# A change to a kernel

A Trainium2 kernel in raw Bass. Each change is traced through the code before it is run; then its result is given, and at the end why.

## The inputs

From the reference program:

~~~python
D_MODEL = 1024
BATCH = 1
SEQ = 256
DEPTH = 2
MLA_HEADS = 8
MLA_NOPE = 64
MLA_ROPE = 32
MLA_V = 64
MLA_QK = MLA_NOPE + MLA_ROPE
MLA_Q_RANK = 256
MLA_KV_RANK = 128
ROPE_THETA = 10000.0
Q_BLOCK = 128
MOBA_HEADS = 8
MOBA_HEAD_DIM = 64
MOBA_W = MOBA_HEADS * MOBA_HEAD_DIM
MOBA_BLOCK = 256
MOBA_TOPK = 3
MOBA_Q_CHUNK = 16
S5_GROUP = 16
S5_GROUPS = D_MODEL // S5_GROUP
S5_STATE = 64
S5_CHUNK = 128
DT_MIN = 1e-3
DT_MAX = 1e-1
D_FF = 4 * D_MODEL
EPS = 1e-6
N_EVEN = (DEPTH + 1) // 2
N_ODD = DEPTH // 2
IN_SIZES = [MLA_Q_RANK, MLA_KV_RANK, MLA_ROPE, MOBA_W, MOBA_W, MOBA_W]
IN_COLS = sum(IN_SIZES)
IN_SPLITS = [int(v) for v in np.cumsum(IN_SIZES)[:-1]]
MIX_WIDTH = MLA_HEADS * MLA_V + MOBA_W
DEPTH_2 = 1
D_MIX = D_MODEL
CONV_CH = D_MIX // 2
CONV_GROUPS = 8
CONV_K = 3
N_HEADS = 8
N_KV_HEADS = 2
HEAD_DIM = 64
ATTN_WIDTH = N_HEADS * HEAD_DIM
KV_WIDTH = N_KV_HEADS * HEAD_DIM
IN_WIDTH = 3 * CONV_CH + ATTN_WIDTH + 2 * KV_WIDTH
WINDOW = 128
BLOCK = 128
def setup_inputs(seed=0):
    out = dict(first_inputs(seed))
    for name, value in second_inputs(seed + 1).items():
        if name != "x":
            out[name + "_2"] = value
    return out
def setup_inputs(seed=0):
    import zlib
    import numpy as np
    out = dict(_drawn_inputs(seed))
    spreads = {}
    factors = {'mix_norm_g': 5.642,
     'g_cq': 8.0,
     'g_ckv': 8.0,
     'g_qn_mla': 8.0,
     'g_kn_mla': 8.0,
     'g_qn_moba': 8.0,
     'g_kn_moba': 8.0,
     'lam_re': 64.0,
     'lam_im': 30.368,
     'log_dt': 34.544,
     'b_re': 40.392,
     'b_im': 41.152,
     'c_re': 42.0,
     'c_im': 40.736,
     'b_ada_2': 3.953,
     'norm1_g_2': 2.674,
     'q_norm_g_2': 8.0,
     'k_norm_g_2': 8.0,
     'sinks_2': 200.0,
     'rel_bias_2': 11.591,
     'conv_out_g_2': 102.439,
     'attn_out_g_2': 100.492,
     'norm2_g_2': 30.16,
     'ffn_norm_g': 4.872,
     'peer_wq_2': 3.788,
     'peer_keys_2': 3.868,
     'peer_u_2': 4.853,
     'peer_v_2': 3.876}
    for name, (base, spread) in spreads.items():
        noise = np.random.default_rng([zlib.crc32(name.encode()), seed]).standard_normal(out[name].shape)
        drawn = base * np.exp(spread * noise) if base else spread * noise
        out[name] = jnp.asarray(drawn.astype(out[name].dtype))
    for name, factor in factors.items():
        out[name] = (out[name] * factor).astype(out[name].dtype)
    return out
~~~

## The kernel

This version passes the check below. Parts that the changes do not touch are left out, as marked.

~~~python
import math
from contextlib import ExitStack
import concourse.bass as bass
from concourse import mybir
import numpy as np
ALU = mybir.AluOpType
ACT = mybir.ActivationFunctionType
AX = mybir.AxisListType
F32 = mybir.dt.float32
F32R = mybir.dt.float32r
U32 = mybir.dt.uint32
I32 = mybir.dt.int32
NEG = -1.0e30
EPS = 1e-6
UNIT = 1024
NRAW = 4
CUT = 512
NHL = 4
AHEAD = 3
NGA = 84
OFF_X = 0
OFF_RING = 32768
OFF_XR = OFF_RING + NRAW * UNIT
OFF_GB = OFF_XR + 2048
OFF_HN = OFF_GB + 2048
OFF_SM = OFF_HN + 2048
def small_layout():
    cols = [("ident", 128), ("cmask", 128), ("iota", 128), ("bones", 128), ("ones", 128),
            ("cos", 32), ("sin", 32), ("hpar", 2), ("iota16", 16),
            ("mixg", 16), ("ffng", 16), ("n1g", 8), ("n2g", 8), ("gcq", 2), ("gckv", 1),
            ("gqmla", 1), ("gkmla", 1), ("gqmoba", 1), ("gkmoba", 1), ("qng", 1), ("kng", 1),
            ("c", 8), ("bada", 32), ("convw", 12), ("convg", 4), ("attng", 4), ("dskip", 8),
# ... lines 33 to 38 left out
SML, SMN = small_layout()
OFF_ST = OFF_SM + SMN
NST = 420
OFF_SCR = OFF_ST + NST
WORDS = OFF_SCR + 512
class Line:
    def __init__(self, eng, sem):
        self.eng, self.sem, self.n, self.todo, self.seen = eng, sem, 0, [], {}
        self.prev = None
    def wait(self, *after):
        for tok in after:
            if tok is None:
                continue
            if isinstance(tok, list):
                self.wait(*tok)
                continue
            sem, val = tok
            if self.seen.get(id(sem), 0) < val:
                self.seen[id(sem)] = val
                self.todo.append(lambda s=sem, v=val: self.eng.wait_ge(s, v))
    def __call__(self, fn, *after, inc=True):
        self.wait(*after)
        if inc:
            self.n += 1
            self.todo.append(lambda: fn(self.eng).then_inc(self.sem, 1))
            self.prev = (self.sem, self.n)
            return self.prev
        self.todo.append(lambda: fn(self.eng))
        return None
    def dma(self, fn, sem, *after):
        self.wait(*after)
        self.todo.append(lambda: fn(self.eng).then_inc(sem, 16))
# ... lines 71 to 77 stand in the diff
        hth = ctx.enter_context(nc.sbuf_tensor("act_hi", [128, 2048], F32R))
        htl = ctx.enter_context(nc.sbuf_tensor("act_lo", [128, 2048], F32R))
        wh = ctx.enter_context(nc.sbuf_tensor("w_hi", [128, NHL * CUT], F32R))
        wl = ctx.enter_context(nc.sbuf_tensor("w_lo", [128, NHL * CUT], F32R))
        ps = [ctx.enter_context(nc.psum_tensor(f"ps{i}", [128, 512], F32)) for i in range(8)]
        sem = lambda n: ctx.enter_context(nc.semaphore(n))
        P = Line(nc.tensor, sem("pe_done"))
        D = Line(nc.vector, sem("dve_done"))
        A = Line(nc.scalar, sem("act_done"))
        G = Line(nc.gpsimd, sem("pool_done"))
        ring_sem = [sem(f"ring{i}") for i in range(NRAW)]
        in_sem = sem("inputs")
# ... lines 90 to 95 stand in the diff
            for d in dims:
                n *= d
            ap = ar[p0:p1, off:off + n]
            if len(dims) == 2:
                ap = ap.rearrange("p (a b) -> p a b", a=dims[0])
            elif len(dims) == 3:
                ap = ap.rearrange("p (a b c) -> p a b c", a=dims[0], b=dims[1])
            return ap
        def sm(name, p1=128):
            o, n = SML[name]
            return ar[0:p1, OFF_SM + o:OFF_SM + o + n]
        def B(ap, shape):
            return ap.to_broadcast(list(shape))
        def bank(i, *dims, off=0):
            n = 1
            for d in dims:
                n *= d
            ap = ps[i][:, off:off + n]
            if len(dims) == 2:
                ap = ap.rearrange("p (a b) -> p a b", a=dims[0])
            elif len(dims) == 3:
                ap = ap.rearrange("p (a b c) -> p a b c", a=dims[0], b=dims[1])
            return ap
        fr = [[] for _ in range(8)]
        st_at = [0]
        def stat(n):
            assert st_at[0] + n <= NST - 32
            o = OFF_ST + st_at[0]
            st_at[0] += n
            return o
        plan = []
        for j, n in enumerate((512, 512, 512, 416)):
            plan += [("w_in", T[f"w_in{j}"][u], 2 * n, 2) for u in range(4)]
        plan += [("w_o", T["w_o"][u], UNIT, 2) for u in range(8)]
        for layer in range(2):
            ff = [("w_ff1", T["w_ff1"][layer, u], UNIT, 2) for u in range(32)]
            ff += [("w_ff2", T["w_ff2"][layer, u], UNIT, 2) for u in range(32)]
            plan += ff
            if layer == 0:
                plan += [("w_glu", T["w_glu"][u], UNIT, 2) for u in range(16)]
        plan += [("w_qkv", T["w_qkv0"][u], UNIT, 2) for u in range(4)]
        plan += [("w_qkv", T["w_qkv1"][u], 512, 2) for u in range(4)]
        plan += [("w_conv", T["w_conv"][u], UNIT, 2) for u in range(12)]
        plan += [("w_out", T["w_out"][u], UNIT, 2) for u in range(8)]
        plan += [("peer_wq", T["peer_wq"][u], UNIT, 2) for u in range(16)]
        plan += [("keys", T["keys"][u], UNIT, 0) for u in range(2)]
        plan += [("peer_u", T["peer_u"][u], UNIT, 2) for u in range(128)]
        plan += [("peer_v", T["peer_v"][u], UNIT, 2) for u in range(128)]
        raw_free = {}
        cuts = [(i, c) for i, x in enumerate(plan) for c in range(x[3])]
        hl_ready, hl_free = {}, {}
        at = dict(plan=0, made=0, taken=0)
        def raw(i):
            o = OFF_RING + (i % NRAW) * UNIT
            return ar[:, o:o + plan[i][2]], (ring_sem[i % NRAW], 16 * (i // NRAW + 1))
        def cut_weights(n):
# ... lines 152 to 156 left out
            free = hl_free.get(n - NHL)
            hi, lo = wh[:, o:o + w], wl[:, o:o + w]
            A(act(hi, src, ACT.Copy), landed, free)
            D(tt(lo, src, hi.bitcast(F32), ALU.subtract), A.prev, free)
            raw_free[i] = [D.prev]
            hl_ready[n] = [A.prev, D.prev]
        def take(name):
# ... lines 164 to 169 left out
            while at["made"] <= min(n + AHEAD, len(cuts) - 1):
# ... lines 171 to 181 left out
        def mms(lst, after=()):
            tok = None
            for k, (o, l, r, s, e) in enumerate(lst):
                tok = P(lambda eng, o=o, l=l, r=r, s=s, e=e: eng.matmul(o, l, r, start=s, stop=e),
                        *(after if k == 0 else ()), inc=(k == len(lst) - 1))
            return tok
        def p3(o, l, r, s, e):
            return [(o, l[0], r[0], s, False), (o, l[0], r[1], False, False), (o, l[1], r[0], False, e)]
        def tps(lst, after=()):
            tok = None
            for k, (o, i, idn) in enumerate(lst):
                tok = P(lambda eng, o=o, i=i, idn=idn: eng.transpose(o, i, idn),
                        *(after if k == 0 else ()), inc=(k == len(lst) - 1))
            return tok
        ident = sm("ident")
        xr = V(OFF_XR, 2, 1024)
        HH = hth[:, :].rearrange("p (a b) -> p a b", a=8)
        HL = htl[:, :].rearrange("p (a b) -> p a b", a=8)
# ... lines 200 to 205 left out
        def tt(o, a, b, op):
            return lambda e: e.tensor_tensor(o, a, b, op)
        def ts(o, a, s1, s2, op0, op1=None):
            if op1 is None:
# ... lines 210 to 213 left out
        def act(o, a, f, **k):
            return lambda e: e.activation(o, a, f, **k)
        def cp(o, a):
            return lambda e: e.tensor_copy(o, a)
        def rstd(ss, n, dst, *after):
            D(ts(dst, ss, 1.0 / n, EPS, ALU.mult, ALU.add), *after)
# ... lines 220 to 242 stand in the diff
                tp = tps([(bank(bk, 4, 128)[:, k, :], hn[:, t, (4 * b + k) * 128:(4 * b + k + 1) * 128], ident)
# ... lines 244 to 250 stand in the diff
                g = gain[:, 4 * b:4 * b + 4]
                D(tt(dst, bank(bk, 4, 128), B(g.unsqueeze(2), [128, 4, 128]), ALU.mult), norm_tp[n], free)
                fr[bk] = [D.prev]
                if shift is not None:
                    h = shift[:, 4 * b:4 * b + 4]
                    D(tt(dst, dst, B(h.unsqueeze(2), [128, 4, 128]), ALU.add), D.prev)
                if cut:
                    A(act(HH[sl], dst, ACT.Copy), D.prev, free)
                    his.append(A.prev)
                    toks.append(A.prev)
                    if n > 0:
                        low(n - 1)
                else:
# ... lines 264 to 269 stand in the diff
            for _ in gen:
                pass
            return P.prev
        def weave(main, side):
            for _ in main:
                next(side, None)
        def lin_tok_steps(name, n, lhs, ready, done, b0=0):
            bks = (b0, b0 + 1)
            ready_of = ready if callable(ready) else lambda k: ready
            for k in range(8):
                h, l, ok, no = take(name)
                lst = []
                for t in range(2):
                    lst += p3(bank(bks[t], n), [x[:, k, t * 128:(t + 1) * 128] for x in lhs], (h, l), k == 0, k == 7)
                tk = mms(lst, [ok, ready_of(k)] + ([fr[bks[0]], fr[bks[1]]] if k == 0 else []))
                hl_free[no] = tk
                if k < 7:
                    yield
            for t in range(2):
                done(t, bks[t], tk)
            yield
        def lin_T(name, bk, half, ready, free=()):
            for _ in lin_T_steps(name, bk, half, ready, free):
                pass
            return P.prev
        def lin_T_steps(name, bk, half, ready, free=()):
            for c in range(2):
                h, l, ok, no = take(name)
                h, l = [x.rearrange("p (k n) -> p k n", k=4) for x in (h, l)]
                lst = []
                for kk in range(4):
# ... lines 301 to 319 stand in the diff
        pj_tok = {}
        def block(j, b0):
            n = (512, 512, 512, 416)[j]
            def done(t, bk, tk):
# ... lines 324 to 330 stand in the diff
            so = stat(4)
            s4 = ar[:, so:so + 4]
            for t in range(2):
                A(act(V(SC + 768, 256), proj[:, t, 0:256], ACT.Square, accum_out=s4[:, t:t + 1]), pj_tok[0], A.prev)
# ... lines 335 to 338 left out
            A(act(s4, s4, ACT.Sqrt), D.prev)
# ... lines 340 to 348 left out
            gc = ar[:, OFF_SM + SML["gcq"][0]:OFF_SM + SML["gcq"][0] + 3]
# ... lines 350 to 354 left out
            for t in range(2):
                D(tt(cT[:, :, t * 128:(t + 1) * 128], bank(4 + t, 4, 128)[:, 0:3, :], B(gc.unsqueeze(2), [128, 3, 128]),
# ... lines 357 to 359 left out
        for _ in block(0, 0):
            pass
        side = c_norms()
        weave(block(1, 2), side)
        for _ in side:
            pass
        qm = V(QM, 2, 768)
        kv = V(KV, 2, 1024)
        for k in range(2):
            src = V(RANK + 768 * k, 768)
            tk = mms([(bank(2 + 2 * t + hf, 384), cT[:, k, t * 128:(t + 1) * 128], src[:, 384 * hf:384 * hf + 384],
# ... lines 371 to 379 left out
        for hf in range(2):
            tk = mms([(bank(6 * t + hf, 512), cT[:, 2, t * 128:(t + 1) * 128], src[:, 512 * hf:512 * hf + 512],
# ... lines 382 to 386 left out
        cosv = sm("cos").rearrange("p (t a d) -> p t a d", t=2, a=1)
        sinv = sm("sin").rearrange("p (t a d) -> p t a d", t=2, a=1)
        rtmp = [V(SC + 2048 + 256 * m, 2, 8, 16) for m in range(4)]
        def rope(src, dst, nh, *after):
            c, s = B(cosv, [128, 2, nh, 16]), B(sinv, [128, 2, nh, 16])
            x1, x2 = src[:, :, :, 0:16], src[:, :, :, 16:32]
            m = [r[:, :, 0:nh, :] for r in rtmp]
            D(tt(m[0], x1, c, ALU.mult), *after)
            D(tt(m[1], x2, s, ALU.mult))
            D(tt(m[2], x1, s, ALU.mult))
            D(tt(m[3], x2, c, ALU.mult))
            D(tt(dst[:, :, :, 0:16], m[0], m[1], ALU.subtract), D.prev)
            return D(tt(dst[:, :, :, 16:32], m[2], m[3], ALU.add), D.prev)
# ... lines 400 to 402 left out
        def scale_heads(src, n, d, got, key, *after):
            so = stat(n)
            r = ar[:, so:so + n]
# ... lines 406 to 412 left out
            A(act(r, r, ACT.Sqrt), D.prev)
# ... lines 414 to 416 left out
            got[key] = D(tt(src, src, B(r.unsqueeze(2), [128, n, d]), ALU.mult), D.prev)
        sq_free = [None]
        def heads_T(src, nh, d, t, dst, gain, ready, got, key):
            held = None
            for b in range((nh + 3) // 4):
# ... lines 422 to 424 left out
                tk = tps([(ps[bk][0:d, k * 128:(k + 1) * 128], src[:, (4 * b + k) * d:(4 * b + k + 1) * d], ident)
                          for k in range(m)], [ready, fr[bk]])
# ... lines 427 to 437 left out
        def mla_prep():
            rope(kr4, kr4, 1, pj_tok[0], c_r[0])
            r = D.prev
            for t in range(2):
                A(act(kf4[:, t, :, 64:96], B(kr4[:, t, :, :], [128, 8, 32]), ACT.Copy), r)
# ... lines 443 to 451 left out
            for t in range(2):
                yield from heads_T(V(KF + 768 * t, 768), 8, 96, t, kt1, sm("gkmla", 96), prep["k1"], prep, "kt1")
            for t in range(2):
                yield from heads_T(V(QM + 768 * t, 768), 8, 96, t, qt1, sm("gqmla", 96), prep["q1"], prep, "qt1")
        def moba_prep():
            for which, dst, g in ((1, kt2, "gkmoba"), (0, qt2, "gqmoba")):
                for t in range(2):
# ... lines 459 to 461 left out
                    yield from heads_T(src, 8, 64, t, dst, sm(g, 64), prep[which, t], prep, "t2")
        def attention(units, ready):
            n = len(units)
            base = ATT_ST
            tok = [dict() for _ in units]
# ... lines 467 to 471 left out
            def scores(u):
                c = units[u]
                bk = u % 2
                tok[u]["s"] = mms([(bank(bk, 2, c["K"])[:, h, :], c["q"][h], c["k"][h], True, True) for h in range(2)],
                                  [ready(u), fr[bk]])
            def mask(u):
# ... lines 478 to 482 left out
                if c["bias"] is not None:
                    D(tt(sv, sp, c["bias"], ALU.add), tok[u]["s"], war)
                elif K == 128:
                    D(tt(sv, sp, B(sm("cmask").unsqueeze(1), [128, 2, 128]), ALU.add), tok[u]["s"], war)
                else:
                    D(tt(sv[:, :, 128:256], sp[:, :, 128:256], B(sm("cmask").unsqueeze(1), [128, 2, 128]), ALU.add),
# ... lines 489 to 493 left out
                if c["sink"] is not None:
# ... lines 495 to 498 left out
            def exps(u):
# ... lines 500 to 503 left out
                if units[u]["sink"] is not None:
                    A(act(SE[:, u, :], SE[:, u, :], ACT.Exp), tok[u]["m"])
                tok[u]["e"] = A.prev
            def norm(u):
                sv, dn = sbuf(u), DN[:, u, :]
                if units[u]["sink"] is not None:
# ... lines 510 to 528 left out
            def values(u):
# ... lines 530 to 533 left out
                tok[u]["o"] = mms([(ps[bk][64 * h:64 * h + 64, 0:128], c["v"][h][kb], pt[:, h * nk + kb, :],
                                    kb == 0, kb == nk - 1) for h in range(2) for kb in range(nk)],
                                  [tok[u]["pt"], fr[bk]])
            def out_copy(u):
# ... lines 538 to 543 stand in the diff
                    if 0 <= step - k < n:
                        stages[k](step - k)
# ... lines 546 to 551 stand in the diff
        for fam in range(2):
            qt, kt, d = ((qt1, kt1, 96), (qt2, kt2, 64))[fam]
            for hp in range(4):
                for t in range(2):
# ... lines 556 to 564 left out
        def att_ready(u):
            if u < 8:
                return [prep["kt1"], prep["qt1"], kv_r, got_in]
            return [prep["t2"], pj_tok[3], got_in]
        def mixer0():
            moba = moba_prep()
            steps = attention(units, att_ready)
            for step in range(8):
                next(steps)
                for _ in range(3):
                    next(moba, None)
                yield
            for _ in moba:
                pass
            yield from steps
        side = mla_prep()
        weave(block(2, 6), side)
        weave(block(3, 6), side)
        for _ in side:
            pass
        heads_banks[0] = (6, 7)
        for _ in mixer0():
# ... lines 587 to 593 stand in the diff
                    if gate is None:
                        D(tt(xs, bank(bk, 512), xs, ALU.add), tk)
                    else:
                        tmp = V(OFF_HN + 512 * t, 512)
# ... lines 598 to 609 stand in the diff
        ct2 = ar[:, CO + 8:CO + 16]
        MT = OFF_ST + NST - 32
        modT = V(MT, 4, 8)
        gb = V(OFF_GB, 2, 1024)
        def ada_setup():
            A(act(ct2, sm("c"), ACT.Exp, scale=-1.0), got_in)
            D(ts(ct2, ct2, 1.0, None, ALU.add), A.prev)
            D(lambda e: e.reciprocal(ct2, ct2), D.prev)
            D(tt(cond, ct2, sm("c"), ALU.mult), D.prev)
# ... lines 619 to 624 left out
        def ada_fetch(n, *after):
            if n < ada_at["stop"]:
                A.dma(lambda e, n=n: e.dma_start(ada_slot(n), T["w_ada"][n]), ada_sem[n % 4], ada_used.get(n - 4),
# ... lines 628 to 652 left out
        def ada_use():
            if ada_at["pending"] is None:
                return
            n, acc, tok = ada_at["pending"]
            ada_at["pending"] = None
            part, j = n // 4, n % 4
# ... lines 659 to 665 stand in the diff
                          for m in range(2)], [tok, fr[7]])
                b0 = OFF_SM + SML["bada"][0] + 8 * row + 2 * j
                D(tt(modT[:, row, 2 * j:2 * j + 2], ps[7][:, 0:2], ar[:, b0:b0 + 2], ALU.add), tk)
            fr[7] = [D.prev]
# ... lines 670 to 677 left out
        def down(name, units, src_of, ready_of, ada=False):
            nxt = None
            for q in range(4):
                hq_free[q] = P.prev
            nxt = cut_pair(src_of(0), 0, ready_of(0))
            for j in range(units // 2):
                (hi, lo), ok2 = nxt
                for m in range(2):
                    for hf in range(2):
                        h, l, ok, no = take(name)
                        lst = []
                        for t in range(2):
                            lst += p3(bank(2 + 2 * t + hf, 512), [x[:, m, t * 128:(t + 1) * 128] for x in (hi, lo)],
                                      (h, l), j == 0 and m == 0, j == units // 2 - 1 and m == 1)
                        tk = mms(lst, [ok, ok2] + (fr[2] + fr[3] + fr[4] + fr[5] if j == 0 and m == 0 else []))
                        hl_free[no] = tk
# ... lines 694 to 700 left out
        def ffn(layer, x_ready, war, ada=False, side=None):
            hr = norm_T(sm("ffng")[:, 8 * layer:8 * layer + 8], x_ready, 0)
            if ada:
                hn_free[0] = P.prev
                ada_part(ada, hn_free[0])
            aT = V(0, 32, 256)
            done = {}
            for j in range(16):
                bk = j % 2
                for m in range(2):
                    tk = lin_T("w_ff1", bk, m, hr, fr[bk] if m == 0 else ())
# ... lines 712 to 714 left out
                    if side is not None:
                        next(side, None)
                d = aT[:, 2 * j:2 * j + 2, :]
                A(act(d, bank(bk, 2, 256), ACT.Relu), tk, war, hr)
                fr[bk] = [A.prev]
                done[j] = D(tt(d, d, d, ALU.mult), A.prev)
            tk = down("w_ff2", 32, lambda j: V(512 * j, 512), lambda j: done[j], ada)
            while ada and (ada_at["n"] < ada or ada_at["pending"]):
                ada_load()
                ada_use()
            toks = []
            for t in range(2):
                for hf in range(2):
                    b = 2 + 2 * t + hf
                    xs = xr[:, t, 512 * hf:512 * (hf + 1)]
                    D(tt(xs, bank(b, 512), xs, ALU.add), tk)
                    fr[b] = [D.prev]
                toks.append(D.prev)
            return toks, tk
# ... lines 734 to 736 left out
        def s5_prep(war):
            L, LI, LT = sm("lre"), sm("lim"), sm("ldt")
# ... lines 739 to 741 left out
            A.dma(lambda e: e.dma_start(V(4096, 1024), T["b5"]), key_sem, war)
            A.dma(lambda e: e.dma_start(V(5120, 1024), T["c5"]), key_sem)
# ... lines 744 to 805 left out
            G(lambda e: e.memset(Er[:, :, 0:1], 1.0), war)
            G(lambda e: e.memset(Ei[:, :, 0:1], 0.0))
            G(cp(pr, cs), base)
            G(cp(pi, sn))
            qr, qi, q1 = row(23), row(24), row(25)
            n = 1
            while n < 256:
                for o in range(0, n, 32):
                    w = min(32, n)
                    tm = V(OFF_HN, 32, w)
                    a, b = B(pr.unsqueeze(2), [128, 32, w]), B(pi.unsqueeze(2), [128, 32, w])
                    lo, up = slice(o, o + w), slice(n + o, n + o + w)
                    G(tt(tm, Ei[:, :, lo], b, ALU.mult), G.prev)
                    G(tt(Er[:, :, up], Er[:, :, lo], a, ALU.mult))
                    G(tt(Er[:, :, up], Er[:, :, up], tm, ALU.subtract), G.prev)
                    G(tt(tm, Er[:, :, lo], b, ALU.mult), G.prev)
                    G(tt(Ei[:, :, up], Ei[:, :, lo], a, ALU.mult))
                    G(tt(Ei[:, :, up], Ei[:, :, up], tm, ALU.add), G.prev)
                G(tt(qr, pr, pr, ALU.mult))
                G(tt(q1, pi, pi, ALU.mult))
                G(tt(qi, pr, pi, ALU.mult))
                G(tt(pr, qr, q1, ALU.subtract), G.prev)
                G(tt(pi, qi, qi, ALU.add), G.prev)
                n *= 2
            S5["e"] = G.prev
# ... lines 831 to 833 left out
            hp = sm("hpar")
            for ri, dst in ((0, BTr), (1, BTi)):
                for h in range(2):
                    D(ts(dst[:, :, 64 * h:64 * h + 64], bl[:, ri, :, :], hp[:, h:h + 1], None, ALU.mult), bc_r)
# ... lines 838 to 840 left out
            crb, cib = B(cr.unsqueeze(2), [128, 32, 16]), B(ci.unsqueeze(2), [128, 32, 16])
# ... lines 842 to 849 left out
            for h in range(2):
                mask = sm("bones")[:, 64 * h:64 * h + 1]
# ... lines 852 to 856 left out
            S5["r"] = ex
        S5 = {}
        BTr, BTi = V(BO, 8, 128), V(BO + 1024, 8, 128)
        W1, W1n, W2 = V(WO, 32, 32), V(WO + 1024, 32, 32), V(WO + 2048, 32, 32)
# ... lines 861 to 866 stand in the diff
        def ring5(base, n, m):
            return lambda q: [V(b + 256 * k, 256) for b in [base[q % m]] for k in range(n)]
        turned = ring5([0, 1024], 4, 2)
        vbuf = ring5([2048, 2560], 2, 2)
# ... lines 871 to 875 left out
        tq = [dict() for _ in range(32)]
        def s5_in(q):
# ... lines 878 to 880 left out
            bu[q] = mms([(bank(bk, 2, 256)[:, 0, :], BTr[rows, c, :], hT[rows, c, :], True, True),
                         (bank(bk, 2, 256)[:, 1, :], BTi[rows, c, :], hT[rows, c, :], True, True)],
                        [hr, tab_r, fr[bk]])
        def s5_turn(q):
# ... lines 885 to 896 left out
            G(tt(v1, a1, a2, ALU.add), dm, tq[q - 2]["h"] if q > 1 else None)
            G(tt(v2, a3, a4, ALU.subtract))
            tq[q]["v"] = G.prev
        def s5_scan(q):
            v1, v2 = vbuf(q)
            h1, h2 = hbuf(q)
            rb = B(r_ap[:, q:q + 1], [128, 256])
# ... lines 904 to 907 left out
        def s5_back(q):
# ... lines 909 to 913 left out
            G(tt(a2, h2, ei, ALU.mult), tq[q]["h"], pe_c.get(q - 3))
            G(tt(a3, h1, ei, ALU.mult))
            tq[q]["a"] = [D.prev, G.prev]
        def s5_out(q):
# ... lines 918 to 921 left out
            pe_c[q] = mms([(yo, W1[:, q, :], a1, True, False), (yo, W1n[:, q, :], a2, False, False),
                           (yo, W2[:, q, :], a3, False, False), (yo, W2[:, q, :], a4, False, True)],
                          [tq[q]["a"], fr[yb] if j == 0 else None])
        def s5_gelu(q):
# ... lines 926 to 929 left out
            ds = sm("dskip")[:, c:c + 1]
# ... lines 931 to 934 left out
            tk = cut_act(HH[:, c, :], HL[:, c, :], g, A.prev, ff_last)
# ... lines 936 to 946 left out
        for j in range(2):
# ... lines 948 to 950 left out
            def gates(t, bk, tk, j=j):
# ... lines 952 to 955 left out
                fr[vb] = [D.prev]
                fr[bk] = [A.prev]
                xs = xr[:, t, 512 * j:512 * (j + 1)]
                D(tt(xs, xs, s, ALU.add), D.prev)
# ... lines 960 to 966 stand in the diff
        hr = norm_T(gsc, x_r, 20480, shift=modT[:, 0, :], extra=D.prev)
        WB = 16384
        A.dma(lambda e: e.dma_start(V(WB, 2048), T["wbias"]), key_sem, ff_last, x_r)
        A.dma(lambda e: e.dma_start(V(WB + 2048, 256), T["wmask"]), key_sem)
        wb_in = (key_sem, 64)
        wb = V(WB, 8, 256)
        wb_r = D(tt(wb, wb, B(V(WB + 2048, 256).unsqueeze(1), [128, 8, 256]), ALU.add), wb_in)
        pj2 = V(4096, 2, 768)
        pj2_t = []
        for j, n in enumerate((512, 256)):
# ... lines 977 to 983 stand in the diff
        cvT = V(CV, 12, 256)
        cv = lambda k: cvT[:, k, :]
        yT = V(YC, 4, 256)
        y_r = {}
        def conv_chunk(c, ready):
            cg, hh, bg = cv(3 * c), cv(3 * c + 1), cv(3 * c + 2)
            y = yT[:, c, :]
            G(tt(cg, cg, hh, ALU.mult), ready)
            D(ts(y, cg, cw[:, 2, c:c + 1], None, ALU.mult), G.prev)
            D(stt(y[:, 1:256], cg[:, 0:255], cw[:, 1, c:c + 1], y[:, 1:256], ALU.mult, ALU.add), D.prev)
            D(stt(y[:, 2:256], cg[:, 0:254], cw[:, 0, c:c + 1], y[:, 2:256], ALU.mult, ALU.add), D.prev)
            y_r[c] = G(tt(y, y, bg, ALU.mult), D.prev)
        def conv_steps():
            for j in range(6):
                bk = 6 + j % 2
                for m in range(2):
                    for _ in lin_T_steps("w_conv", bk, m, hr, fr[bk] if m == 0 else ()):
                        yield
                A(act(cvT[:, 2 * j:2 * j + 2, :], bank(bk, 2, 256), ACT.Copy), P.prev, ff_last, x_r)
                fr[bk] = [A.prev]
                ready = A.prev
                yield
                if j in (1, 2, 4, 5):
                    conv_chunk({1: 0, 2: 1, 4: 2, 5: 3}[j], ready)
# ... lines 1008 to 1011 left out
        oT2 = V(OO2, 4, 256)
        units = []
        for hp in range(4):
            for t in range(2):
# ... lines 1016 to 1018 left out
                so = OFF_SM + SML["sinks"][0] + 2 * hp
                units.append(dict(K=K, q=[qt3[0:64, h, t * 128:(t + 1) * 128] for h in hs],
                                  k=[kt3[0:64, kh, 0:K]] * 2,
                                  v=[[pj2[:, kb, 640 + 64 * kh:704 + 64 * kh] for kb in range(2)]] * 2,
                                  bias=wb[:, 2 * hp:2 * hp + 2, 128 * (1 - t):256], sink=ar[:, so:so + 2],
                                  o=oT2[:, hp, t * 128:(t + 1) * 128]))
        def window():
            sq_free[0] = [ff_last, x_r]
            for t in range(2):
                q = pj2[:, t, 0:512]
                yield from scale_heads(q.rearrange("p (a b) -> p a b", a=8), 8, 64, prep, ("q", t), pj2_t[0])
                yield
                k = pj2[:, t, 512:640]
                yield from scale_heads(k.rearrange("p (a b) -> p a b", a=2), 2, 64, prep, ("k", t), pj2_t[1])
                yield
# ... lines 1034 to 1050 stand in the diff
            D(ts(s2, bank(bk, 2, 256), 1.0, EPS, ALU.mult, ALU.add), tk)
            fr[bk] = [D.prev]
            A(act(s2, s2, ACT.Sqrt), D.prev)
            rooted = A.prev
            yield
            D(lambda e: e.reciprocal(s2, s2), rooted)
            r = D.prev
            for m in range(2):
                D(stt(src[:, m, :], src[:, m, :], gain[:, m:m + 1], s2[:, m, :], ALU.mult, ALU.mult), r)
            A(act(HH[:, c:c + 2, :], src, ACT.Copy), D.prev, hT_free)
            hi = A.prev
# ... lines 1062 to 1073 stand in the diff
        hr = norm_T(gsc, x_r, 20480, shift=modT[:, 2, :], extra=D.prev)
        X = V(0, 128, 256)
        QP, SCO = 28672, 24576
        qp = V(QP, 16, 256)
        scs = V(SCO, 2, 16, 128)
        att_all = [D.prev, A.prev, P.prev]
        for j in range(8):
            bk = j % 2
            for m in range(2):
                tk = lin_T("peer_wq", bk, m, hr, fr[bk] if m == 0 else ())
# ... lines 1084 to 1086 left out
        kw = [take_raw("keys") for _ in range(2)]
        sc_t = {}
        for b in range(4):
            src, landed, i = kw[b // 2]
            k8 = src.rearrange("p (a b) -> p a b", a=8)
            for t in range(2):
                bk = 2 + (4 * t + b) % 4
                tk = mms([(bank(bk, 4, 128)[:, m, :], qp[:, 4 * b + m, t * 128:(t + 1) * 128], k8[:, 4 * (b % 2) + m, :],
# ... lines 1095 to 1102 left out
        def u_pair(j):
            for m in range(2):
                yield from lin_T_steps("peer_u", j % 2, m, hr, fr[j % 2] if m == 0 else ())
            u_done[j] = P.prev
        u_done = {}
        def u_out(j, spread_to=0, ready=None):
            bk, tk = j % 2, u_done[j]
            xs = X[:, 2 * j:2 * j + 2, :]
            toks = []
            if spread_to < 256:
                A(act(xs[:, :, spread_to:256], bank(bk, 2, 256)[:, :, spread_to:256], ACT.Gelu_apprx_tanh), tk, ready,
                  att_all)
                toks.append(A.prev)
            if spread_to > 0:
# ... lines 1117 to 1119 left out
                D(tt(xs[:, :, 0:spread_to], xs[:, :, 0:spread_to], w, ALU.mult), A.prev, ready)
                u_scr[0] = D.prev
                toks.append(D.prev)
            fr[bk] = [A.prev]
            u_tok[j] = toks
# ... lines 1125 to 1137 left out
        def top16(jobs, *after):
            tok = [list(after), list(after)]
# ... lines 1140 to 1151 left out
        def select():
            for t in range(2):
# ... lines 1154 to 1159 left out
                for q in (slice(0, 4), slice(4, 8)):
                    D(tt(CAND[:, q], B(va[:, q, 0, :].unsqueeze(3), [128, 4, 16, 16]),
                         B(va[:, q, 1, :].unsqueeze(2), [128, 4, 16, 16]), ALU.add), D.prev)
# ... lines 1163 to 1197 left out
                itv = V(OFF_GB, 3, 256)[:, :, t * 128:(t + 1) * 128]
# ... lines 1199 to 1202 left out
        side = select()
        for j in range(NGA // 2):
            for n, _ in enumerate(u_pair(j)):
                if n % 2:
                    next(side, None)
            u_out(j)
        for _ in side:
            pass
        it_r = picked["all"]
        iaT, ibT, gT_ = V(OFF_GB, 256), V(OFF_GB + 256, 256), V(OFF_GB + 512, 256)
        nib, ng = V(OFF_GB + 768, 64, 2), V(OFF_GB + 896, 64, 2)
# ... lines 1214 to 1216 left out
        iota = sm("iota")
# ... lines 1218 to 1228 left out
        def spread_ones(s):
# ... lines 1230 to 1232 left out
            ia4 = B(iaT[:, 4 * s:4 * s + 4].unsqueeze(2), [128, 4, 128])
            D(tt(oa, ia4, B(iota.unsqueeze(1), [128, 4, 128]), ALU.is_equal), *before)
            made = [D.prev]
            for k in range(4):
# ... lines 1237 to 1240 left out
                elif k == 1 or k == 2 and s % 2:
                    made.append(G(ts(ob[:, k, :], iota, ibT[:, n:n + 1], g1, ALU.is_equal, ALU.mult), *before))
# ... lines 1243 to 1246 left out
        def spread_mm(s, oa, ob, made):
            bk = 2 + s % 4
            tk = mms([(bank(bk, 4, 128)[:, k, :], oa[:, k, :], ob[:, k, :], True, True) for k in range(4)],
# ... lines 1250 to 1254 left out
        s, evaced, known, late, gen, ones = 0, 0, NGA // 2, None, None, None
        for i, (j, n) in enumerate(cuts_left):
# ... lines 1257 to 1259 left out
            next(gen)
            if n == 3:
                next(gen, None)
            if late is not None:
# ... lines 1264 to 1268 left out
            if due:
                if ones is not None:
                    spread_mm(*ones)
                ones = (s, *spread_ones(s))
# ... lines 1273 to 1277 left out
        spread_mm(*ones)
        while spread_q:
# ... lines 1280 to 1283 left out
        tk = down("peer_v", 128, lambda j: V(512 * j, 512), lambda j: [spread, u_tok[j]])
        outd = out.rearrange("a (t p) d -> p (a t) d", p=128)
        for t in range(2):
            for hf in range(2):
                b = 2 + 2 * t + hf
                xs = xr[:, t, 512 * hf:512 * (hf + 1)]
                tmp = V(OFF_HN + 512 * (2 * t + hf), 512)
                D(tt(tmp, bank(b, 512), gb[:, 1, 512 * hf:512 * (hf + 1)], ALU.mult), tk, spread)
                D(tt(xs, tmp, xs, ALU.add), D.prev)
            A.dma(lambda e, t=t: e.dma_start(outd[:, t, :], xr[:, t, :]), out_sem, D.prev)
# ... lines 1294 to 1299 stand in the diff
        @block.sync
        def _(e):
            loads.run()
        @block.scalar
        def _(e):
            A.run()
        @block.gpsimd
        def _(e):
            G.run()
        @block.vector
        def _(e):
            D.run()
        @block.tensor
        def _(e):
            P.run()
def _cols(v, n):
    return np.ascontiguousarray(v.reshape(n, 128).T)
# ... lines 1317 to 1330 left out
def _arrays(a):
# ... lines 1332 to 1338 left out
    sml["ones"] = np.ones((128, 128), f)
# ... lines 1340 to 1346 left out
    sml["mixg"] = np.concatenate([_cols(a["mix_norm_g"][l], 8) for l in range(2)], 1)
# ... lines 1348 to 1360 left out
    sml["attng"] = _cols(a["attn_out_g_2"][0], 4)
    sml["dskip"] = _cols(a["d_skip"][0], 8)
    sml["sinks"] = np.broadcast_to(a["sinks_2"][0], (128, 8))
    st = lambda v: v.reshape(32, 128).T
# ... lines 1365 to 1367 left out
    small = np.concatenate([np.broadcast_to(sml[n], (128, w)).astype(f) for n, (_, w) in SML.items()], 1)
    r = {"small": small, "x": a["x"][0]}
    r["gb"] = np.broadcast_to(np.concatenate([ba[2], ba[5]]), (128, 2048))
    w = a["w_in"][0]
    for j in range(3):
        r[f"w_in{j}"] = _units_tok(w[:, 512 * j:512 * j + 512])
# ... lines 1374 to 1391 left out
    r["w_out"] = _units_tok(a["w_out_2"][0])
# ... lines 1393 to 1401 left out
def kernel(**inputs):
# ... lines 1403 to 1407 left out
    T = {}
    feed = {}
    for name, v in arrays.items():
        feed[f"in_{name}"] = v
        T[name] = nc.dram_tensor(f"in_{name}", v.shape, _mybir.dt.from_np(v.dtype), kind="ExternalInput").ap()
# ... lines 1413 to 1416 left out
~~~

## The check

Each version is built for the chip and then run in the instruction-level simulator with its race detector on. The run must end, and the outputs must be finite and agree with the reference within bounds. A version can fail by a data race, a semaphore race, a deadlock, NaN or inf, wrong values, a read of memory that it has not written, or a refusal by the build. The simulator fills memory that was never written with NaN and refuses most reads of bytes that still belong to an earlier tile.

## Change 1, to the kernel above

~~~diff
--- before.py
+++ after.py
@@ -71,7 +71,7 @@
     def run(self):
         for t in self.todo:
             t()
-def build(nc, T, out):
+def build(nc, T, out, snap=None):
     ctx = ExitStack()
     with ctx:
         ar = ctx.enter_context(nc.sbuf_tensor("arena", [128, WORDS], F32))
@@ -90,6 +90,8 @@
         out_sem = sem("outputs")
         key_sem = sem("bias_in")
         rank_sem = sem("rank_weights")
+        gb_sem = sem("gate_bias")
+        x_sem = [sem(f"x{t}") for t in range(2)]
         ada_sem = [sem(f"ada{i}") for i in range(4)]
         def V(off, *dims, p0=0, p1=128):
             n = 1
@@ -220,23 +222,30 @@
             A(act(dst, dst, ACT.Sqrt), D.prev)
             return D(lambda e: e.reciprocal(dst, dst), A.prev)
         norm_tp = {}
-        def norm_T(gain, ready, at_raw, shift=None, extra=None, cut=True):
+        first_half = [None]
+        def by_k(h):
+            return lambda k: h[0] if k < 4 else h[1]
+        def norm_T(gain, ready, at_raw, shift=None, extra=None, cut=True, early_root=True):
             hT = V(at_raw, 8, 256)
             free = P.prev
             toks, his = [], []
-            so = stat(2)
+            so = stat(3)
             ss = ar[:, so:so + 2]
+            if early_root:
+                A(act(ar[:, so + 2:so + 3], sm("ones")[:, 0:1], ACT.Sqrt), got_in)
             for t in range(2):
                 A(act(hn[:, t, :], xr[:, t, :], ACT.Square, accum_out=ss[:, t:t + 1]), ready[t], extra)
             sq = A.prev
             rstd(ss, 1024, ss, sq)
             rs = D.prev
             def low(n):
-                t, b = n // 2, n % 2
+                t, b = n % 2, n // 2
                 sl = (slice(None), slice(4 * b, 4 * b + 4), slice(t * 128, (t + 1) * 128))
                 toks.append(D(tt(HL[sl], hT[sl], HH[sl].bitcast(F32), ALU.subtract), his[n], free))
+                if n == 1:
+                    first_half[0] = list(toks)
             for n in range(4):
-                t, b = n // 2, n % 2
+                t, b = n % 2, n // 2
                 half = slice(512 * b, 512 * b + 512)
                 hd = D(ts(hn[:, t, half], xr[:, t, half], ss[:, t:t + 1], None, ALU.mult), rs)
                 bk = 4 + n
@@ -244,7 +253,7 @@
                           for k in range(4)], [hd, fr[bk]])
                 norm_tp[n] = tp
             for n in range(4):
-                t, b = n // 2, n % 2
+                t, b = n % 2, n // 2
                 bk = 4 + n
                 sl = (slice(None), slice(4 * b, 4 * b + 4), slice(t * 128, (t + 1) * 128))
                 dst = hT[sl]
@@ -264,6 +273,7 @@
                     toks.append(D.prev)
             if cut:
                 low(3)
+                return [first_half[0], toks]
             return toks
         def lin_tok(name, n, lhs, ready, done, b0=0):
             gen = lin_tok_steps(name, n, lhs, ready, done, b0)
@@ -301,19 +311,22 @@
                     k = 4 * c + kk
                     lst += p3(bank(bk, 2, 256)[:, half, :], (h[:, kk, :], l[:, kk, :]), (HH[:, k, :], HL[:, k, :]),
                               k == 0, k == 7)
-                hl_free[no] = mms(lst, [ok, ready] + list(free))
+                hl_free[no] = mms(lst, [ok, ready[c]] + list(free))
                 yield
+        for t in range(2):
+            A.dma(lambda e, t=t: e.dma_start(xr[:, t, :], T["x"][128 * t:128 * t + 128, :]), x_sem[t])
         A.dma(lambda e: e.dma_start(V(OFF_SM, SMN), T["small"]), in_sem)
-        A.dma(lambda e: e.dma_start(xr, T["x"].rearrange("(t p) d -> p t d", p=128)), in_sem)
-        A.dma(lambda e: e.dma_start(V(OFF_GB, 2048), T["gb"]), in_sem)
-        got_in = (in_sem, 48)
+        got_x = [(x_sem[0], 16), (x_sem[1], 16)]
+        got_in = (in_sem, 16)
         RANK = 28800
         G.dma(lambda e: e.dma_start(V(RANK, 2, 768), T["w_uq"].rearrange("k p n -> p k n")), rank_sem, got_in)
         G.dma(lambda e: e.dma_start(V(RANK + 1536, 1024), T["w_ukv"]), rank_sem)
         got_rank = (rank_sem, 32)
+        G.dma(lambda e: e.dma_start(V(OFF_GB, 2048), T["gb"]), gb_sem)
+        got_gb = (gb_sem, 16)
+        hT_r = norm_T(sm("mixg")[:, 0:8], got_x, 22528, early_root=False)
         for n, d in (("gqmla", 96), ("gqmoba", 64), ("qng", 64)):
             qg_r = D(ts(sm(n), sm(n), float(d) ** -0.5, None, ALU.mult), got_in)
-        hT_r = norm_T(sm("mixg")[:, 0:8], [got_in, got_in], 22528)
         PROJ, QM, KV, KF, OO = 0, 3904, 5440, 7488, 9024
         QT1, KT1, QT2, KT2, SC = 11072, 13120, 15168, 17216, 19264
         proj = V(PROJ, 2, 1952)
@@ -324,7 +337,7 @@
                 A(act(proj[:, t, 512 * j:512 * j + n], bank(bk, n), ACT.Copy), tk)
                 fr[bk] = [A.prev]
                 pj_tok[j] = A.prev
-            return lin_tok_steps("w_in", n, (HH, HL), hT_r, done, b0)
+            return lin_tok_steps("w_in", n, (HH, HL), by_k(hT_r), done, b0)
         cT = V(SC, 3, 256)
         c_r = []
         def c_norms():
@@ -538,6 +551,7 @@
                 bk = 4 + u % 2
                 A(act(units[u]["o"], ps[bk][:, 0:128], ACT.Copy), tok[u]["o"])
                 fr[bk] = [A.prev]
+                att_out[u] = A.prev
             stages = [scores, mask, exps, norm, turn, copy, values, out_copy]
             for step in range(n + len(stages) - 1):
                 for k in range(len(stages) - 1, -1, -1):
@@ -546,6 +560,7 @@
                 att_r[0] = A.prev
                 yield
         att_r = [None]
+        att_out = {}
         ATT_ST = 24576
         oT = V(OO, 8, 256)
         units = []
@@ -587,7 +602,7 @@
             pass
         heads_banks[0] = (2, 3, 4, 5)
         att = att_r[0]
-        def mix_out(wname, ready, gate=None):
+        def mix_out(wname, ready, gate=None, side=iter(())):
             for j in range(2):
                 def done(t, bk, tk, j=j):
                     xs = xr[:, t, 512 * j:512 * (j + 1)]
@@ -598,12 +613,13 @@
                         D(tt(tmp, bank(bk, 512), gate[:, 512 * j:512 * (j + 1)], ALU.mult), tk)
                         D(tt(xs, tmp, xs, ALU.add), D.prev)
                     fr[bk] = [D.prev]
-                lin_tok(wname, 512, (HH, HL), ready, done, 2 * j)
+                weave(lin_tok_steps(wname, 512, (HH, HL), ready, done, 6 if gate is not None and j == 0 else 2 * j), side)
             return [D.prev, D.prev]
         oT_r = []
         for c in range(4):
             oT_r += cut_act(HH[:, 2 * c:2 * c + 2, :], HL[:, 2 * c:2 * c + 2, :], oT[:, 2 * c:2 * c + 2, :], att, P.prev)
         x_r = mix_out("w_o", oT_r)
+        if snap: snap("x1", nc, A, D, V(OFF_XR, 2048))
         EO, BO, WO, CI = 16384, 8192, 10240, 13312
         CO = stat(16)
         cond = ar[:, CO:CO + 8]
@@ -659,7 +675,7 @@
             if part in (2, 5):
                 tk = mms([(bank(7, 256), sm("ones"), acc, True, True)], [tok, fr[7]])
                 g = gb[:, 0 if part == 2 else 1, 256 * j:256 * (j + 1)]
-                D(tt(g, bank(7, 256), g, ALU.add), tk, got_in)
+                D(tt(g, bank(7, 256), g, ALU.add), tk, got_gb)
             else:
                 row = {0: 0, 1: 1, 3: 2, 4: 3}[part]
                 tk = mms([(ps[7][:, m:m + 1], acc[:, 128 * m:128 * (m + 1)], sm("ones")[:, 0:1], True, True)
@@ -861,6 +877,7 @@
         side = s5_prep([att, x_r[1]])
         x_r, ff_last = ffn(0, x_r, att, ada=64, side=side)
         assert next(side, None) is None and "tab" in S5
+        if snap: snap("x2", nc, A, D, V(OFF_XR, 2048))
         tab_r, e_ready, r_ap = S5["tab"], S5["e"], S5["r"]
         hr = norm_T(sm("mixg")[:, 8:16], x_r, 6144, extra=e_ready, cut=False)
         hT = V(6144, 8, 256)
@@ -960,7 +977,9 @@
                 glu_free[t] = D.prev
             lin_tok("w_glu", 512, (HH, HL), g_tok, vals, 0 if j == 0 else 4)
             tk = lin_tok("w_glu", 512, (HH, HL), g_tok, gates, 2)
+        if snap: snap("x3", nc, A, D, V(OFF_XR, 2048))
         x_r, ff_last = ffn(1, [D.prev, D.prev], [tk, D.prev], ada=96)
+        if snap: snap("x4", nc, A, D, V(OFF_XR, 2048)); snap("gb", nc, A, D, V(OFF_GB, 2048)); snap("modT", nc, A, D, V(MT, 32))
         gs = stat(8)
         gsc = ar[:, gs:gs + 8]
         D(stt(gsc, modT[:, 1, :], 1.0, sm("n1g"), ALU.add, ALU.mult), D.prev)
@@ -977,7 +996,7 @@
             def done(t, bk, tk, j=j, n=n):
                 A(act(pj2[:, t, 512 * j:512 * j + n], bank(bk, n), ACT.Copy), tk, ff_last, x_r)
                 fr[bk] = [A.prev]
-            lin_tok("w_qkv", n, (HH, HL), hr, done, 2 * j)
+            lin_tok("w_qkv", n, (HH, HL), by_k(hr), done, 2 * j)
             pj2_t.append(A.prev)
         CV, YC = 0, 14336
         cw = sm("convw").rearrange("p (j c) -> p j c", j=3)
@@ -1034,17 +1053,11 @@
                 yield from heads_T(q, 8, 64, t, qt3, sm("qng", 64), prep["q", t], prep, "q3")
                 yield from heads_T(k, 2, 64, t, kt3, sm("kng", 64), prep["k", t], prep, "k3")
             yield from attention(units, lambda u: [prep["q3"], prep["k3"], wb_r])
-        side = window()
-        weave(conv_steps(), side)
-        hT_free = P.prev
-        for _ in side:
-            pass
-        att = att_r[0]
         w_ready = {}
         def group_rms(c, src, gain, sq_at, *after):
             s2 = V(sq_at, 2, 256)
             A(act(s2, src, ACT.Square), *after)
-            bk = c // 2
+            bk = (6, 7, 0, 1)[c // 2]
             tk = mms([(bank(bk, 2, 256)[:, m, :], sm("bones"), s2[:, m, :], True, True) for m in range(2)],
                      [A.prev, fr[bk]])
             yield
@@ -1062,12 +1075,27 @@
             yield
             D(tt(HL[:, c:c + 2, :], src, HH[:, c:c + 2, :].bitcast(F32), ALU.subtract), hi, hT_free)
             w_ready[c] = w_ready[c + 1] = [hi, D.prev]
+        att_out.clear()
+        side = window()
+        weave(conv_steps(), side)
+        hT_free = P.prev
         gens = [group_rms(c, yT[:, c:c + 2, :], sm("convg")[:, c:c + 2], 3072 + 256 * c, y_r[c], y_r[c + 1])
                 for c in (0, 2)]
-        gens += [group_rms(4 + c, oT2[:, c:c + 2, :], sm("attng")[:, c:c + 2], 10240 + 256 * c, att) for c in (0, 2)]
-        while gens:
-            gens = [g for g in gens if next(g, 1) is None]
-        x_r = mix_out("w_out", lambda k: w_ready[k], gate=gb[:, 0, :])
+        for _ in side:
+            for g in gens:
+                next(g, None)
+        for g in gens:
+            for _ in g:
+                pass
+        gens = [group_rms(4 + c, oT2[:, c:c + 2, :], sm("attng")[:, c:c + 2], 10240 + 256 * c,
+                          *[att_out[u] for u in range(2 * c, 2 * c + 4)]) for c in (0, 2)]
+        def rest():
+            for _ in range(4):
+                for g in gens:
+                    next(g, None)
+                yield
+        x_r = mix_out("w_out", lambda k: w_ready[k], gate=gb[:, 0, :], side=rest())
+        if snap: snap("x5", nc, A, D, V(OFF_XR, 2048))
         gs = stat(8)
         gsc = ar[:, gs:gs + 8]
         D(stt(gsc, modT[:, 3, :], 1.0, sm("n2g"), ALU.add, ALU.mult), D.prev)
@@ -1294,6 +1322,7 @@
         A.wait((out_sem, 32))
         assert at["plan"] == len(plan)
         loads = Line(nc.sync, None)
+        loads.wait(got_x)
         for i, (_, ap, words, _) in enumerate(plan):
             loads.dma(lambda e, ap=ap, i=i: e.dma_start(raw(i)[0], ap), ring_sem[i % NRAW], raw_free.get(i - NRAW))
         block = ctx.enter_context(nc.Block())
~~~

### Trace

1. Hunks in order.
 - `build` gains `snap=None`, and guarded `if snap: snap(...)` lines appear.
 - New semaphores `gb_sem` and `x_sem[0..1]`.
 - `norm_T`: `stat(3)` for `stat(2)`; an optional Sqrt of `sm("ones")` into word `so + 2`; `t, b = n % 2, n // 2`; `first_half`; returns `[first_half[0], toks]` when `cut`.
 - `lin_T_steps` waits on `ready[c]`.
 - Input DMAs: two x halves on `x_sem`, then `small` on `in_sem`, with `got_in = (in_sem, 16)`. `gb` moves to the Pool queue with `gb_sem`. The first `norm_T` moves ahead of the `qg_r` loop, with `got_x` and `early_root=False`.
 - `w_in` and `w_qkv` use `by_k`.
 - `att_out[u]` is recorded. `mix_out` weaves a side and uses banks 6, 7 for the gated j = 0. The ada gate add waits `got_gb`.
 - The window and group_rms section is rescheduled; `group_rms` uses banks `(6, 7, 0, 1)`.
 - `loads.wait(got_x)`.

2. snap: the printed `build` defaults it to None, so those lines emit nothing unless a caller passes it; the call itself is left out. This closes.

3. `first_half` order. With `cut`, trip n = 0 appends hi0. Trip 1 appends hi1, then `low(0)` appends lo0. Trip 2 appends hi2, then `low(1)` appends lo1 and takes the copy: [hi0, hi1, lo0, hi2, lo1]. Trips 0 and 1 are (t, b) = (0,0) and (1,0), the chunks k = 0..3 for both token halves. The last trip runs `low(2)`, and `low(3)` follows. `by_k` gives `h[0]` for k < 4, and `lin_T_steps` has `k = 4 * c + kk`, so c = 0 reads k 0..3 and c = 1 waits on all of `toks`. Closed by `if n == 1: first_half[0] = list(toks)`.

4. Does every caller accept the nested return? `Line.wait` recurses into lists, so `A(act(d, ...Relu), tk, war, hr)` works. The `cut=False` call returns the flat list and feeds `s5_in`, which does not index it. `w_ff1`, `w_conv`, `peer_wq` and `peer_u` all receive a cut result. This closes.

5. `stat(3)`: six `norm_T` calls add six words. The assertion is `st_at[0] + n <= NST - 32`; several `stat` users are left out, so the total cannot be formed.

6. Semaphore counts: each `x_sem[t]` gets one DMA and is waited at 16; `in_sem` has one DMA and 16; `gb_sem` has one and 16. No wait can be met by a different increment. `gb` is read in `ada_use` behind `got_gb`; the later gate reads on D follow that wait on the same line. No fault among the counts.

7. Data brought by `small`: which first readers now have a wait on `in_sem`? The old first call passed `[got_in, got_in]` with 48, covering x, small and gb. The new call is `norm_T(sm("mixg")[:, 0:8], got_x, 22528, early_root=False)`. Follow its chain.
 - A: `A(act(hn[:, t, :], xr[:, t, :], ACT.Square, ...), ready[t], extra)` waits `(x_sem[0], 16)`, then `(x_sem[1], 16)`; `extra` is None. The Sqrt that would wait `got_in` is skipped by `early_root=False`.
 - D: `rstd` waits `sq`; the `hd` writes wait `rs`. No `in_sem` here.
 - P: `tps([... ident) ...], [hd, fr[bk]])` waits `hd`, and `fr[4..7]` are still empty lists. It reads `ident = sm("ident")`, at OFF_SM.
 - D: `D(tt(dst, bank(bk, 4, 128), B(gain.unsqueeze(2), ...)), norm_tp[n], free)` reads `mixg`, also in OFF_SM. It waits the transpose, and `free` is `P.prev`.

8. Is there another route to `in_sem` on these lines? The D loop for `qg_r` waits `got_in`, but it now stands after `norm_T`, so its wait enters D's list later than the gain multiplies. The `G.dma` for `w_uq` waits `got_in` on G, and nothing in the norm chain waits on a G token or `rank_sem`. P has no earlier printed instruction. Lines 200 to 205 are left out, but they precede the definition of `got_in`, and every printed line of `norm_T` is accounted for. Of the input semaphores, the loads line waits only those in `got_x`. A's `cut_weights` comes later and concerns the ring.

9. Could the x DMAs finishing imply that `small` has landed? The order on A is x0, x1, then small. `small` is issued last, so a full `x_sem` count says nothing of it. The Trainium skill's DMA page also states that two DMAs through one engine are not ordered in completion, and that the guarantee available is the completion semaphore. So the `small` write into OFF_SM and the PE read of `ident` are unordered; the `mixg` read on D likewise. The finding is a race on SBUF, for the first transpose of the kernel.

10. Remaining places. `group_rms` has three yields, so four `next` calls finish it and set `w_ready`. `rest()` steps after main trips k = 0, 1, 2, 3, and trip k = 4 looks up `w_ready[4]` after the fourth step. The lookup is lazy through `ready_of(k)`, so no missing key. The keys 0..3 are set by the first pair of generators, drained before `mix_out`.

11. Banks: group_rms on 6, 7 follows conv's use through `fr[bk]`, and banks 0, 1 follow the attention scores through `fr[bk]`. The gated j = 0 linear on 6, 7 waits `fr[6]` and `fr[7]`, set by `D(ts(s2, bank(...)))`. The PE order in `mix_out` is k = 0, then bones, and so on; bones wait on A squares that depend on `att_out`, which earlier PE work feeds. No cycle is seen.

12. `att_out`: `att_out.clear()` precedes window, whose eight units fill keys 0..7. For c = 0, units 0..3 are hp 0 and 1; for c = 2, units 4..7. These match `oT2[:, c:c + 2, :]`. The squares are written at 10240 + 256 * c, and the first group no longer waits for all units. Whether that overlaps live window scratch depends on layout lines left out.

13. Weighing. The missing `in_sem` wait is met first, at the start of the kernel, and holds on every schedule as an absent ordering. If the bytes landed late, the read would meet unwritten memory. The race detector is expected to report the `small` DMA against the transpose's read of `ident`. The rest traced shows no certain fault. The forecast is a data race.

Verdict before the run: it fails with a data race (chance of passing: 7 in 100).

### Result

The version failed with a data race.

~~~text
RaceCondition: Single-core race (core 0)
READ(arena) without proper synchronization with prior op WRITE(arena) that updates inputs to 16, but this READ only waited on inputs >= 0. The prior op is SDMA packets on HWDGE queue of Activation (qActDynamicHW) engines 0,1,2,3,4,5,6,7,8,9,10,11,12,13,14,15 (#2 on engine 0).
Prior Instruction I-994 : ACT DMACopy out=[dt.float32@arena_set+43008:[[44891, 128], [1, 951]]] in=[dt.float32@in_small_set:[[951, 128], [1, 951]]] queue=qActDynamicHW mode=Copy oob_is_err=True cce_op=AluOpType.bypass single_packet=False ant_dge_precooked=True  update:S[inputs]+=16
Current Instruction I-10967 :  PE Matmult wait:S[dve_done]>=3 out=[dt.float32@ps4_set:[[512, 128], [1, 128]]] in=[dt.float32@arena_set+43008:[[44891, 128], [1, 128]], dt.float32@arena_set+40960:[[44891, 128], [1, 128]]] start_tensor_calc=True stop_tensor_calc=True is_transpose=True tile_size=(128, 128) tile_position=(0, 0) 
~~~

## Trying a fix

Steps 7 to 9 found this fault. I-994 is the `small` load, 951 words, which adds 16 to `inputs`; I-10967 is the ps4 transpose reading `ident`, with only dve_done>=3 waited. The transposes and the `mixg` multiplies need `got_in`; waiting there leaves the squares early.

~~~diff
--- before.py
+++ after.py
@@ -251,5 +251,5 @@
                 bk = 4 + n
                 tp = tps([(bank(bk, 4, 128)[:, k, :], hn[:, t, (4 * b + k) * 128:(4 * b + k + 1) * 128], ident)
-                          for k in range(4)], [hd, fr[bk]])
+                          for k in range(4)], [hd, fr[bk], got_in])
                 norm_tp[n] = tp
             for n in range(4):
@@ -259,5 +259,5 @@
                 dst = hT[sl]
                 g = gain[:, 4 * b:4 * b + 4]
-                D(tt(dst, bank(bk, 4, 128), B(g.unsqueeze(2), [128, 4, 128]), ALU.mult), norm_tp[n], free)
+                D(tt(dst, bank(bk, 4, 128), B(g.unsqueeze(2), [128, 4, 128]), ALU.mult), norm_tp[n], free, got_in)
                 fr[bk] = [D.prev]
                 if shift is not None:
~~~

PE and the Vector line now each wait for `inputs` at 16 before their first read of `small`; the DMA depends on neither, so no cycle arises. `Line.seen` drops the repeated waits in later norms, and `got_in` is defined before the first call. No count or space changes. The remaining risk is a fault the first race hid, chiefly in the rescheduled window and `group_rms`, whose scratch layout is partly left out. Chance of passing: 84 in 100.

The patched version passed the check.

The pass confirms that ordering PE's first transposes behind `inputs` at 16 cures the race, though the patched version was not run on a chip. The squares can still start on `got_x` alone, so nothing of the change is given up. The wait on the `mixg` multiply adds no order, being implied through `norm_tp[n]`; no run tested either hunk alone. The printed code shows no other place to mend.

## Why change 1 failed

The rule comes from the code and the Trainium skill's DMA page: a reader of DMA data must be ordered behind the completion of the DMA that brings it, and issue order on one queue does not order the writes of two DMAs.

Before the change, `[got_in, got_in]` at 48 gated the first Square, and the whole chain of transposes and gain multiplies behind it.

A chip is exposed too: nothing there holds PE until `small` lands. Stale `ident` would spoil the transposes; how often is not run.

The trace in hindsight. Steps 7 to 9 decided it, and they hold. The `mixg` read is the second exposure that the trace named, and the repair covers it through the transposes.

Step 5 (the stat total) and step 12 (window scratch near 10240 + 256 * c) rested on left-out lines. The patched version keeps `stat(3)`, `att_out` and the new banks, and it passed, so the assertion in `stat` holds and the check found no race in the rescheduled window.

To carry over. When one input semaphore is split so that a consumer can start earlier, list every operand of that consumer's whole chain, constants such as an identity or a gain included, and check that each read is still ordered, by its own wait or through an earlier one, behind the completion of the DMA that brings it.
